# A change to a kernel

A Trainium2 kernel in raw Bass. Each change is traced through the code before it is run; then its result is given, and at the end why.

## The inputs

From the reference program:

~~~python
D_MODEL = 1024
BATCH = 1
SEQ = 1024
DEPTH = 1
CHUNK = 64
EPS = 1e-6
D_MIX = D_MODEL
CONV_K = 4
SSD_HEADS = 8
SSD_HEAD_DIM = 64
SSD_DIM = SSD_HEADS * SSD_HEAD_DIM
SSD_GROUPS = 2
SSD_STATE = 128
SSD_CONV_DIM = SSD_DIM + 2 * SSD_GROUPS * SSD_STATE
ATT_HEADS = 4
ATT_KV_HEADS = 2
ATT_HEAD_DIM = 64
ATT_DIM = ATT_HEADS * ATT_HEAD_DIM
ATT_KV_DIM = ATT_KV_HEADS * ATT_HEAD_DIM
WINDOW = 128
WIN_CHUNKS = WINDOW // CHUNK
GDN_HEADS = 4
GDN_HEAD_K = 64
GDN_HEAD_V = 64
GDN_KDIM = GDN_HEADS * GDN_HEAD_K
GDN_DIM = GDN_HEADS * GDN_HEAD_V
GDN_CONV_DIM = 2 * GDN_KDIM + GDN_DIM
FF = ((8 * D_MODEL // 3 + 255) // 256) * 256
IN_SIZES = (ATT_DIM, ATT_KV_DIM, ATT_KV_DIM,
            SSD_DIM, SSD_CONV_DIM, SSD_HEADS,
            GDN_CONV_DIM, GDN_DIM, GDN_HEADS, GDN_HEADS)
IN_COLS = sum(IN_SIZES)
GRID_W = 64
HEAD_DIM = 64
N_Q_HEADS = 8
N_KV_HEADS = 2
GQA_GROUP = N_Q_HEADS // N_KV_HEADS
ATTN_WIDTH = N_Q_HEADS * HEAD_DIM
Q_BLOCK = 128
CHUNK_2 = 128
def setup_inputs(seed=0):
    out = dict(first_inputs(seed))
    for name, value in second_inputs(seed + 1).items():
        if name != "x":
            out[name + "_2"] = value
    return out
def setup_inputs(seed=0):
    import zlib
    import numpy as np
    out = dict(_drawn_inputs(seed))
    spreads = {}
    factors = {'attn_sinks': 64.0,
     'ssd_conv_b': 5.304,
     'gdn_dt_bias': 33.688,
     'gdn_norm_w': 3.557,
     'norm_gain_2': 3.81,
     'q_gain_2': 8.0,
     'k_gain_2': 8.0,
     'ln_v_gain_2': 8.0,
     'ln_v_bias_2': 33.575,
     'b_spatial_2': 8.0,
     'b_merge_2': 8.0,
     'gdn_A_log': 8.0}
    for name, (base, spread) in spreads.items():
        noise = np.random.default_rng([zlib.crc32(name.encode()), seed]).standard_normal(out[name].shape)
        drawn = base * np.exp(spread * noise) if base else spread * noise
        out[name] = __import__('jax').numpy.asarray(drawn.astype(out[name].dtype))
    for name, factor in factors.items():
        out[name] = (out[name] * factor).astype(out[name].dtype)
    return out
~~~

## The kernel

This version passes the check below. Parts that the changes do not touch are left out, as marked.

~~~python
from contextlib import ExitStack
from itertools import islice
import numpy as np
import concourse.bass as bass
from concourse import mybir
F32 = mybir.dt.float32
F32R = mybir.dt.float32r
BF16 = mybir.dt.bfloat16
I32 = mybir.dt.int32
ALU = mybir.AluOpType
ACT = mybir.ActivationFunctionType
AX = mybir.AxisListType.X
P = 128
T = 1024
NT = T // P
D = 1024
KD = D // P
# ... lines 18 to 24 left out
O2_Q, O2_K, O2_V, O2_GA, O2_U, O2_VI, O2_GB, O2_M = 0, 512, 640, 768, 1280, 1792, 2304, 2816
# ... lines 26 to 49 left out
def weight_units():
    ws, units = [], []
    def add(name, kt, row, pieces, kinds):
        ws.append((name, kt, row, pieces))
        for s, kind in enumerate(kinds):
            units.append(dict(w=len(ws) - 1, kt=kt, sub=s, kind=kind))
# ... lines 56 to 75 left out
    def gate(f):
# ... lines 77 to 84 left out
    for _, _, _, _, parts, _ in DOWN:
        for p in PAIRS:
            ws.append(("ffn_w_down", None, p, parts))
# ... lines 88 to 108 stand in the diff
DOWN = (
    ("M4", [(1, 1)], None, SUB, [(1, 0), (0, 0)], [(0, 0, None), (1, 0, None)]),
# ... lines 111 to 133 left out
def schedule(units):
    by = {u["kind"]: n for n, u in enumerate(units)}
# ... lines 136 to 139 left out
    def run(kinds, after=lambda kd: []):
        for kd in kinds:
            if kd not in begun:
                s.append(("unit", by[kd]))
            s.extend([x for d, x in late if d <= 0])
            late[:] = [(d - 1, x) for d, x in late if d > 0] + list(after(kd))
# ... lines 146 to 170 left out
    def at(kind, c, lv=None):
# ... lines 172 to 212 left out
    for m in range(pairs):
        nxt = m + 1 < pairs
        s += [("a2x", (m, 2))] + [("a2v", (m, 0)), ("a2x", (m, 3))] + exps(2 * m + 4) + [("a2v", (m, 1))] + scores(2 * m + 5)
        s += [("a2x", (m + 1, 0))] * nxt + [("a2v", (m, 2))] + [("a2x", (m + 1, 1))] * nxt
# ... lines 217 to 237 stand in the diff
    s += tk("wo2", (1, 2, 1), (1, 3, 1)) + [("final", 1)]
    return s
def products_of(item):
    kind, a = item
    made = {"sa": ["bc0", "bc1"], "rk": ["kT", "qT"], "rj": ["kq0", "kq1"]}
    if kind in made:
# ... lines 244 to 253 left out
def build_program(nc, a, out):
    ws, units = weight_units()
    unit_of = {u["kind"]: n for n, u in enumerate(units)}
# ... lines 257 to 262 left out
    for it in sched:
# ... lines 264 to 267 left out
    for it in sched:
        kind, j = it
# ... lines 270 to 300 left out
        before = sorted({bank_last[b] for b in range(b0, b0 + width) if b in bank_last})
# ... lines 302 to 308 left out
    for x, it in enumerate(sched):
        kind, j = it
        if kind in ("unit", "half"):
# ... lines 312 to 322 left out
    for it in sched:
        kind, j = it
        if kind in ("unit", "half", "tk"):
# ... lines 326 to 347 left out
        jobs.append(dict(key=key, slot=s0, user=user, freed=[jobs[x]["user"] for x in freed]))
# ... lines 349 to 361 left out
    for it in sched:
# ... lines 363 to 394 left out
    for it in sched:
# ... lines 396 to 401 left out
    z_dram = nc.dram_tensor("z_spill", [T, 768], F32).ap()
    x1_dram = nc.dram_tensor("x1_spill", [T, D], F32).ap()
# ... lines 404 to 409 stand in the diff
        def sem(name):
            return ctx.enter_context(nc.semaphore(name))
        def sbuf(name, shape, kb, dt=F32):
            return nc.alloc_sbuf_tensor_at(name, [P] + list(shape), dt, offset=SBUF_BASE + int(kb * 1024), align_bytes=8)
        hT = [sbuf("h_hi", [KD, T], 0, F32R), sbuf("h_lo", [KD, T], 32, F32R)]
# ... lines 415 to 427 left out
        cols = sbuf("cols", [112], 106)
# ... lines 429 to 451 left out
        av = sbuf("av", [1 + NT, P], 189)
# ... lines 453 to 459 left out
        cacc = [sbuf(f"cacc{i}", [T], 200.5 + 4 * i) for i in range(2)]
        zst = sbuf("zst", [2, 4, P], 208.5)
        sm = [sbuf(f"sm{i}", [NT, 16], 212.5 + 0.5 * i) for i in range(6)]
# ... lines 463 to 519 left out
        bsum = [m1, m4, m3, ca]
# ... lines 521 to 525 left out
        aoT = sbuf("aoT", [4, T], 108)
# ... lines 527 to 529 left out
        st2 = [sbuf(f"st2_{i}", [T], 180 + 4 * i) for i in range(2)]
        st2q = [sbuf(f"st2q_{i}", [T], 108 + 4 * i) for i in range(2)]
# ... lines 532 to 537 left out
        qkg = sbuf("qkg", [2, 64], 216.5)
        Pb = [sbuf(f"Pb{i}", [T], 180 + 4 * i) for i in range(4)]
# ... lines 540 to 560 stand in the diff
        fgb = sbuf("fgb", [D], 172)
        G = [ctx.enter_context(nc.psum_tensor(f"gemm{i}", [P, T], F32)) for i in range(2)]
        S = [ctx.enter_context(nc.psum_tensor(f"side{i}", [P, 512], F32)) for i in range(4)]
        con_loaded, rest_loaded, small_loaded = sem("con_loaded"), sem("rest_loaded"), sem("small_loaded")
        x_loaded = [sem(f"x_loaded{i}") for i in range(NT)]
        raw_loaded = [sem(f"raw_loaded{i}") for i in range(4)]
        w_split = sem("w_split")
        pool_hi = sem("pool_hi")
        gemm_done = [sem(f"gemm_done{i}") for i in range(4)]
        gemm_read = [sem(f"gemm_read{i}") for i in range(4)]
        side_done = [sem(f"side_done{i}") for i in range(4)]
        side_read = [sem(f"side_read{i}") for i in range(4)]
        act_step, dve_step = sem("act_step"), sem("dve_step")
        N = {k: sem(k) for k in (
            "init_done", "ss_ready", "diag_ready", "hi_ready", "conv_acc", "conv_act", "sm_abs", "sm_exp", "inv_done", "x_exp",
            "sm_arg", "beta_ready", "da_ready", "eacs_ready", "prep_done", "att_max", "att_exp", "rec_kb",
            "rec_vn", "rec_S", "mix_ssd", "mix_gdn", "gated", "sq_gdn", "kbv_ready", "resid_done", "d_hi", "d_low", "d_sum", "d_used", "d_copied", "w_sum_v", "rope_done", "gb_used",
# ... lines 578 to 589 stand in the diff
                             "out_stored"))
        def gemm_bank(n):
            b0, end = gemm_use[n][:2]
            return G[b0 // 2][:] if end > b0 else G[b0 // 2][:, b0 % 2 * 512:b0 % 2 * 512 + 512]
        def unit_done(eng, n):
            kd = units[n]["kind"] if not isinstance(n, tuple) else (None,)
            if isinstance(n, tuple) and n[0] == "dm":
                _, i, x = n
# ... lines 598 to 643 left out
        def gemm_product(eng, n):
            eng.wait_ge(gemm_done[gemm_use[n][1]], gemm_use[n][2])
        def gemm_consumed(eng, n):
            eng.wait_ge(gemm_read[gemm_use[n][1]], gemm_use[n][2])
# ... lines 648 to 663 left out
        def mul_weight(j):
            if j[0] == "dm":
                w = job_raw(j)[0]
                op = DOWN[j[1]][3]
                return raw_quarter(w, 0), None if op is None else raw_quarter(w, 1), op
            w = units[j[0]]["w"]
# ... lines 670 to 677 stand in the diff
            return [hT[x][:, r, t] for x in range(2)]
        def comb_of(q, k):
            b11, b12, b21, b22 = (hfull[:, k + 4 * i, 512 * t:512 * t + 512] for i in range(2) for t in range(2))
            x, y, op = [(b11, b22, ALU.add), (b21, b11, ALU.subtract), (b12, b22, ALU.subtract), (b21, b22, ALU.add), (b11, b12, ALU.add)][q]
# ... lines 682 to 686 left out
        def comb_low(eng, q, k):
            eng.wait_ge(N["comb_hi"], 4 * (1, 0, 2, 3, 4).index(q) + k + 1)
            _, _, _, x, dst = comb_of(q, k)
# ... lines 690 to 695 stand in the diff
        def weight_sum(eng, ops, step, who, n, begun):
            if n not in sum_of or sum_of[n]["who"] != who or n in begun:
# ... lines 698 to 706 left out
        def weight_low(eng, ops, who, n):
# ... lines 708 to 712 left out
            ops.tensor_tensor(quarter(wlo, slot), x, quarter(whi, slot), ALU.subtract).then_inc(w_split, 1)
# ... lines 714 to 720 left out
        def side_consumed(eng, key):
            p = prod[key]
            eng.wait_ge(side_read[p % 4], p // 4 + 1)
        class Steps:
# ... lines 725 to 731 left out
            def frees(self, ins, key):
                p = prod[key]
                ins.then_inc(side_read[p % 4], 1)
                self.eng.wait_ge(side_read[p % 4], p // 4 + 1)
# ... lines 736 to 740 left out
            def frees_gemm(self, ins, n):
                ins.then_inc(gemm_read[gemm_use[n][1]], 1)
                self.eng.wait_ge(gemm_read[gemm_use[n][1]], gemm_use[n][2])
# ... lines 744 to 746 left out
        def hslice(c):
            return slice(c * P, (c + 1) * P)
# ... lines 749 to 754 left out
        def mix_gain(k):
            c = None if k < 2 else 102 + k if k < 6 else 108
            return None if c is None else cols[:, c:c + 1]
        def over(ap, m):
# ... lines 759 to 765 stand in the diff
            if r is not None and (r, 0) in prod:
                p = prod[r, 1 if (r, 1) in prod else 0]
                eng.wait_ge(side_done[p % 4], p // 4 + 1)
        tok_items = {"convT", "zT", "avT", "viT", "q2T"}
# ... lines 770 to 796 left out
        def _(sp):
            def load_weights(w):
                name, kt, row, pieces = ws[w]
                if w >= 4:
                    sp.wait_ge(w_split, raw_free[w - 4])
                if kt is None:
                    for q, (m, n) in enumerate(pieces):
                        src = a[name][(2 * row + m) * P:(2 * row + m + 1) * P, 512 * n:512 * n + 512]
                        sp.dma_start(raw[w % 4][:, 512 * q:512 * q + 512], src).then_inc(raw_loaded[w % 4], 16)
                    return
                src = a[name].rearrange("(k p) n -> p k n", p=P)
                dst = raw[w % 4][:].rearrange("p (k n) -> p k n", k=kt)
                o = 0
                for c0, width in pieces:
                    sp.dma_start(dst[:, :, o:o + width], src[:, row:row + kt, c0:c0 + width]).then_inc(raw_loaded[w % 4], 16)
                    o += width
            def load_z(c):
                if c >= 2:
                    sp.wait_ge(N["gated"], c - 1)
                else:
                    sp.wait_ge(z_out[0], 16 * 6)
# ... lines 818 to 849 left out
            for w in range(2, len(ws)):
                if w == rec_weight:
# ... lines 852 to 866 left out
                    for i in range(2):
                        src = x_blocks[i].rearrange("(g b) (i n) -> (b i) g n", b=4, i=32)
                        dst = qkv[:, :, P * i:P * i + P].rearrange("p c (h n) -> p c h n", h=4)
# ... lines 870 to 873 left out
                if w in (down0 + 5, down0 + 12):
                    part = int(w == down0 + 12)
                    if part == 0:
                        sp.wait_ge(f_out, 16 * len(spilled))
                    gemm_product(sp, (last_up, 6 if part else 4))
                    for key, n in sorted(spilled.items(), key=lambda x: x[1]):
                        if n // 8 == part:
                            sp.dma_start(f_at[key][:], f_dram[n]).then_inc(f_in[part], 16)
                load_weights(w)
            sp.wait_ge(out_stored, 16 * NT)
        @block.gpsimd
        def _(pool):
            step = Steps(pool, N["pool_step"])
            gp = nc.gpsimd
            begun = set()
            split_hi = [0]
            def split(n):
# ... lines 891 to 904 left out
                hi, lo = whi[slot // 2], wlo[slot // 2]
                gp.tensor_scalar(hi[:], raw[key % 4][:], 1.0, 0.0, ALU.mult, ALU.add).then_inc(pool_hi, 1)
                split_hi[0] += 1
                pool.wait_ge(pool_hi, split_hi[0])
                gp.tensor_tensor(lo[:], raw[key % 4][:], hi[:], ALU.subtract).then_inc(w_split, 1)
# ... lines 910 to 912 left out
            for it in sched:
# ... lines 914 to 922 left out
                elif kind == "dsq" and j != (1, 1):
                    t, h = j
                    pool.wait_ge(gain_loaded, 32)
                    for pair in range(2):
# ... lines 927 to 932 stand in the diff
                        side_consumed(pool, (it, k))
                        step(gp.tensor_tensor(hT[1][:, k, t], hfull[:, k, t], hT[0][:, k, t], ALU.subtract), "low_ready")
# ... lines 935 to 981 left out
        def _(pe):
# ... lines 983 to 990 left out
            def unit(n, halves=(0, 1)):
# ... lines 992 to 1000 left out
                hi = whi[slot // 2][:].rearrange("p (k n) -> p k n", k=kt)
                lo = wlo[slot // 2][:].rearrange("p (k n) -> p k n", k=kt)
# ... lines 1003 to 1016 left out
            def down(i, x):
# ... lines 1018 to 1024 left out
                for c in range(4):
# ... lines 1026 to 1031 left out
                    for y in blocks:
                        f = ring[(ND * i + y) % 4]
                        slot = jobs[job_of["dm", i, y]]["slot"]
                        hi, lo = quarter(whi, slot), quarter(wlo, slot)
# ... lines 1036 to 1044 left out
            def tokens(name, h, j, hf):
# ... lines 1046 to 1049 left out
                hi, lo = (x[slot // 2][:].rearrange("p (k n) -> p k n", k=2) for x in (whi, wlo))
                if h == 0:
# ... lines 1052 to 1054 left out
                    else:
                        pe.wait_ge(N["yT_lo"], 2 * j + 2)
# ... lines 1057 to 1074 left out
            def mul(j):
# ... lines 1076 to 1078 left out
                hi, lo = (quarter(x, slot).rearrange("p (k n) -> p k n", k=4) for x in (whi, wlo))
                o = gemm_bank(j)
# ... lines 1081 to 1087 stand in the diff
                last.then_inc(gemm_done[gemm_use[j][1]], 1)
            def transposed(it, blocks):
# ... lines 1090 to 1374 left out
        def _(act):
# ... lines 1376 to 1382 left out
            def z_store(it, hf):
                j = it[1]
                dst = z_dram[hf * 512:hf * 512 + 512, hslice(j)].rearrange("(c p) n -> p c n", p=P)
                act.dma_start(dst, zst[:, hf]).then_inc(z_out[hf], 16)
# ... lines 1387 to 1391 left out
            def unit(n):
# ... lines 1393 to 1420 left out
                elif kind == "ak":
                    gemm_product(act, n)
                    step(af(akT[0:64, 0, P:], g[0:64, :], ACT.Copy))
                    step.frees_gemm(af(akT[64:P, 1, P:], g[64:P, :], ACT.Copy), n)
                elif kind == "gate":
                    gemm_product(act, n)
# ... lines 1427 to 1445 stand in the diff
                    unit_done(act, u)
# ... lines 1447 to 1455 left out
            def block_hi(n):
# ... lines 1457 to 1464 left out
                x, y, _ = down_blocks(n)
# ... lines 1466 to 1478 left out
            def mul(j):
                n, i = j
                kind, before = units[n]["kind"][0], mul_before[0]
# ... lines 1482 to 1488 stand in the diff
                        x = units[n]["kind"][1] // 2, m, int(t.start > 0)
# ... lines 1490 to 1492 left out
                if i in (0, 1, 3):
                    if before is not None:
# ... lines 1495 to 1500 stand in the diff
                        step.frees_gemm(af(dst, gemm_bank(j), ACT.Copy), j)
                    else:
                        step(af(dst, gemm_bank(j), ACT.Copy), "t_copied")
# ... lines 1504 to 1514 left out
            for it in sched:
# ... lines 1516 to 1526 left out
                elif kind == "comb":
# ... lines 1528 to 1531 left out
                    for k in range(4):
                        if j in (2, 4):
                            act.wait_ge(N["comb_add"], 4 * (j == 4) + k + 1)
                        else:
                            act.wait_ge(N["comb_sum"], 4 * (1, 0, 3).index(j) + k + 1)
                        _, _, _, x, dst = comb_of(j, k)
# ... lines 1538 to 1586 left out
                elif kind == "mx":
                    for k in range(KD):
                        b = side_product(act, (it, k))
                        dst = hT[0][:, k, j * 512:j * 512 + 512]
# ... lines 1591 to 1691 left out
                elif kind == "load":
# ... lines 1693 to 1702 left out
                    elif j in (8, 9):
                        r = j - 8
                        act.wait_ge(N["d_sum"], block_sums.index(ND * (3, 5)[r] + ND - 1) + 1)
# ... lines 1706 to 1724 left out
                    elif j == 3:
                        side_consumed(act, (("a2t", NT - 1), 0))
                        side_product(act, (("a2v", (NT * 4 - 1, 0)), 0))
                        act.dma_start(wsr[:], a["w_spatial_2"].rearrange("g i j -> i g j")).then_inc(ln_loaded, 16)
                        src = a["b_spatial_2"]
                        for h in range(2):
                            act.dma_start(bsp[64 * h:64 * h + 64], bass.AP(src.tensor, src.offset + h * P, [[0, 64], [2 * P, 4], [1, P]])).then_inc(ln_loaded, 16)
                        for i, name in enumerate(("ln_v_gain_2", "ln_v_bias_2")):
                            src = a[name]
                            act.dma_start(lnp[:, i, :], bass.AP(src.tensor, src.offset, [[0, P], [1, 512]])).then_inc(ln_loaded, 16)
# ... lines 1735 to 1740 stand in the diff
                elif kind == "q2B":
                    if j == 4:
                        act.wait_ge(x2_out[0], 16)
                        act.wait_ge(x2_out[1], 16)
                    for n in range(4):
                        t = slice(n % 2 * 512, n % 2 * 512 + 512)
                        b = side_product(act, (it, n))
                        dst = qp[:, 2 * j + n // 2, t] if j < 4 else kp[:, n // 2, 0, t]
                        step(af(dst, b[:], ACT.Copy), "hi_ready")
                elif kind == "v2T":
                    for h in range(2):
                        b = side_product(act, (it, h))
                        dst = vp[:, 4 * h:4 * h + 4].rearrange("p c k (s d) -> p c k s d", s=2)[:, :, :, 0, :]
# ... lines 1754 to 1774 left out
                elif kind == "a2v" and j[1] == 3:
                    key = ("a2v", (j[0], 0)), 0
                    if j[0] >= 2:
                        side_product(act, (("a2o", j[0] - 2), 0))
# ... lines 1779 to 1792 stand in the diff
                        if c % 2 == 0:
# ... lines 1794 to 1801 left out
        def _(dve):
# ... lines 1803 to 1819 left out
            def low(dst, b, hi, key=None, gain=None):
                hi_count[0] += 1
                dve.wait_ge(N["hi_ready"], hi_count[0])
                if gain is None:
                    ins = v.tensor_tensor(dst, b, hi, ALU.subtract)
                else:
                    ins = v.scalar_tensor_tensor(out=dst, in0=b, scalar=gain, in1=hi, op0=ALU.mult, op1=ALU.subtract)
# ... lines 1827 to 1831 left out
            def residual(r, c):
                src, dst = (mo, acc)[r][:, c, :], norm_row(r + 1, c)
# ... lines 1834 to 1840 left out
            def unit(n):
# ... lines 1842 to 1851 left out
                elif kind == "up":
                    gemm_consumed(dve, unit_of["gate", j])
# ... lines 1854 to 1879 stand in the diff
                before = 4 * pairs_before(n)
                def add(dst, x, op, last):
                    ins = v.tensor_tensor(dst, x, b, op)
                    if last:
                        step.frees_gemm(ins, j)
                    else:
                        step(ins)
# ... lines 1887 to 1892 stand in the diff
                        add(sg[m][:, t], x, ALU.add, True)
                        return
                    add(dst, x, ALU.add, True)
                    dve.wait_ge(N["sg_ready"], before + (2, 4, 5, 6).index(i) + 1)
                    x = p, m, int(t.start > 0)
                    f = sg[m][:, t] if x in spilled else f_at[x][:]
# ... lines 1899 to 1904 stand in the diff
                    dve.wait_ge(N["t_copied"], copies[0])
                if i == 1:
                    gemm_consumed(dve, (n, 0))
# ... lines 1908 to 1942 left out
            def block_low(n):
# ... lines 1944 to 1946 left out
                x, y, _ = down_blocks(n)
# ... lines 1948 to 1950 left out
            def down_evict(i, c):
# ... lines 1952 to 1960 left out
                for t, h, op in adds:
                    x = acc[:, 4 * t + c, 512 * h:512 * h + 512]
                    ins = v.tensor_tensor(x, x, b, op)
# ... lines 1964 to 1974 left out
            for it in sched:
# ... lines 1976 to 2003 left out
                elif kind == "csum" and j in (0, 1, 3):
                    for k in range(4):
                        comb_source(dve, j, k)
                        x, y, op, dst, _ = comb_of(j, k)
# ... lines 2008 to 2023 left out
                elif kind == "tk":
                    name, h, x, hf = j
                    part = slice(512 * h, 512 * h + 512)
                    for c in range(4 * hf, 4 * hf + 4) if x == 3 else ():
# ... lines 2028 to 2032 left out
                        else:
                            if (h, c) == (0, 0):
                                dve.wait_ge(x2_in, 32)
                            ins = v.tensor_tensor(ob[:, c, part], b, x2[:, c, part], ALU.add)
# ... lines 2037 to 2158 left out
                elif kind == "ao":
                    b = side_product(dve, (it, 0))
                    for p in range(2):
                        o = atts[:, j, :].rearrange("p (k q d) -> p q k d", k=2, q=2)[:, p]
                        s = b[:, 0:256].rearrange("p (k q d) -> p q k d", k=2, q=2)[:, p]
                        ins = v.tensor_tensor(o, s, widen(aden[:, 2 * p:2 * p + 2], 64), ALU.mult)
# ... lines 2165 to 2315 left out
                elif kind == "a2o":
# ... lines 2317 to 2321 left out
                    step.frees(v.tensor_tensor(h64(ot[:, h * 64:h * 64 + P]), b[:, 0:256].rearrange("p (h n) -> p h n", h=2)[:, :, 0:64],
                                               widen(a2r[:], 64), ALU.mult), (it, 0))
# ... lines 2324 to 2344 stand in the diff
                    row_norms(j, "rs_ready")
# ... lines 2346 to 2365 left out
~~~

## The check

Each version is built for the chip and then run in the instruction-level simulator with its race detector on. The run must end, and the outputs must be finite and agree with the reference within bounds. A version can fail by a data race, a semaphore race, a deadlock, NaN or inf, wrong values, a read of memory that it has not written, or a refusal by the build. The simulator fills memory that was never written with NaN and refuses most reads of bytes that still belong to an earlier tile. The race detector takes semaphore waits and drains, with what follows from them, as order. Queue order serves between TensorE's matmuls and transposes, except in the row-tile case below; on another engine it does not order a compute instruction's write after an earlier compute instruction's read, whatever the distance. It also counts as data races, when nothing orders them, two engines on one PSUM bank and 32-partition quadrant, reads included; two matmuls from different row tiles of one tiling mode into one bank and quadrant; and two Pool instructions in which different Q7 cores both read or both write the same 16 partitions, the cores being counted from each operand's start partition. A wait on an engine's compute instruction covers its earlier compute instructions. Most reads of SBUF or PSUM bytes last written under another tensor's name are refused, padding included.

## Change 1, to the kernel above

~~~diff
--- before.py
+++ after.py
@@ -88,21 +88,24 @@
     add("w_in_2", 8, 0, [(O2_K, 128)], [("q2", 4)])
     for j in range(4):
         add("w_in_2", 8, 0, [(O2_Q + 128 * j, 128)], [("q2", j)])
-    add("w_in_2", 8, 0, [(O2_V, 128)], [("v2", 0)])
-    add("w_in_2", 8, 0, [(O2_GA, 128)], [("ga", 0)])
-    for o, kind in ((O2_VI, "vi"), (O2_GA, "ga"), (O2_U, "u2"), (O2_GB, "gb")):
-        for j in range(kind == "ga", 4):
-            add("w_in_2", 8, 0, [(o + 128 * j, 128)], [(kind, j)])
+    def second(kind, j):
+        o = {"v2": O2_V, "ga": O2_GA, "vi": O2_VI, "u2": O2_U, "gb": O2_GB, "sga": O2_M, "sgb": O2_M + 1024}[kind]
+        add("w_in_2", 8, 0, [(o + 128 * j, 128)], [(kind, j)])
+    for kind, j in [("v2", 0), ("ga", 0)] + [("vi", j) for j in range(4)] + [("ga", 1), ("u2", 0), ("u2", 1)]:
+        second(kind, j)
+    for kind, j in MERGED:
+        second(kind, j)
+        second(kind, j + 1)
     for j in range(0, 8, 2):
-        for s in range(2):
-            add("w_in_2", 8, 0, [(O2_M + 128 * (j + s), 128)], [("sga", j + s)])
-        for s in range(2):
-            add("w_in_2", 8, 0, [(O2_M + 1024 + 128 * (j + s), 128)], [("sgb", j + s)])
         add("w_proj_attn_2", 4, 0, [(128 * j, 256)], [("ya", j), ("ya", j + 1)])
         add("w_proj_gmlp_2", 4, 0, [(128 * j, 256)], [("yb", j), ("yb", j + 1)])
     token_major("w_out_2", "wo2")
     return ws, units
 NORMED = (3, 6, 7)
+MERGED = [("u2", 2), ("gb", 0), ("gb", 2), ("ga", 2)] + [(kind, j) for j in (6, 4, 2, 0) for kind in ("sga", "sgb")]
+SIGS = [m for m in MERGED if m[0] in ("sga", "sgb")]
+STORED = 5
+RELOADS = (("sga", 2, 3), ("sga", 4, 0), ("sgb", 4, 1), ("sga", 6, 3), ("sgb", 6, 2))
 EXTRA = {("wo", (1, 2)): 4, ("wo", (1, 3)): 6}
 MUL = (0, 3, 1, 2, 4, 6, 5)
 ADD, SUB = ALU.add, ALU.subtract
@@ -217,21 +220,26 @@
         s += [("a2v", (m, 3))] + exps(2 * m + 5) + scores(2 * m + 6)
         s += [("a2t", m // 4 - 1)] * (m % 4 == 0 and m > 0) + [("a2o", m)]
     s += [("a2t", NT - 1), ("load", 3)]
-    run([("vi", j) for j in range(4)], lambda kd: [(0, ("viT", kd[1]))])
+    for j in range(4):
+        run([("vi", j)], lambda kd: [(0, ("viT", kd[1]))])
+        s += [("c2", j)] * (j < 3)
     run([("ga", 1)], lambda kd: [(0, ("ln", 0))])
-    run([("ga", 2), ("ga", 3)])
-    run([("u2", j) for j in range(4)])
-    run([("gb", 0)], lambda kd: [(0, ("sp", c)) for c in range(4)])
-    run([("gb", 1)], lambda kd: [(0, ("sp", c)) for c in range(4, 8)])
-    run([("gb", 2), ("gb", 3)])
-    s.append(("split4", 0))
+    run([("u2", 0), ("u2", 1)])
+    s += [("sp", 0), ("sp", 1), ("c3", 0), ("sp", 2), ("sp", 3), ("sp", 4), ("c3", 1), ("sp", 5), ("sp", 6), ("sp", 7)]
+    for kd in MERGED:
+        for i in range(7):
+            s += [("mul", (by[kd], i))]
+            if kd == MERGED[-1]:
+                s += [("split4", 0)] * (i == 2) + [("split4", 1)] * (i == 4)
+    s.append(("sig", 0))
     for j in range(0, 8, 2):
-        run([("sga", j), ("sga", j + 1), ("sgb", j), ("sgb", j + 1)])
-        s += [("splity", k) for k in range(6 * (j == 6))]
         run([("ya", j), ("ya", j + 1)])
+        s += [("sig", 1)] * (j == 0) + [("sig", 3)] * (j == 2)
         for x in (j, j + 1):
             run([("yb", x)])
-            s += [("splity", x)] * (j == 6)
+            s += [("splity", x - 1)] * (x > 0)
+        s += [("sig", 2)] * (j == 0) + [("sig", 4)] * (j == 2)
+    s.append(("splity", 7))
     s.append(("load", 4))
     s += tk("wo2", *((h, x, hf) for h, x, hf in ((0, 0, 0), (0, 0, 1), (0, 1, 0), (0, 1, 1), (0, 2, 0), (0, 2, 1), (0, 3, 0), (0, 3, 1))))
     s += tk("wo2", (1, 0, 0), (1, 0, 1), (1, 1, 0), (1, 1, 1), (1, 2, 0), (1, 3, 0)) + [("final", 0)]
@@ -404,6 +412,7 @@
     x2_dram = nc.dram_tensor("x2_spill", [T, D], F32).ap()
     a_blocks = nc.dram_tensor("a_blocks", [NT, 4, 4, 32, 32], F32).ap()
     f_dram = nc.dram_tensor("f_spill", [16, P, 512], F32).ap()
+    sig_dram = nc.dram_tensor("sig_spill", [STORED, P, 2 * T], F32).ap()
     x_blocks = nc.dram_tensor("x_blocks", [2, P, 1024], F32).ap()
     ctx = ExitStack()
     with ctx:
@@ -540,21 +549,25 @@
         PT = [[sbuf(f"PT{i}_{k}", [512], 196 + 4 * i + 2 * k, F32R) for k in range(2)] for i in range(4)]
         ot = sbuf("ot", [512], 212)
         ovt = [sbuf(f"ovt{i}", [256], 214 + i) for i in range(2)]
-        uT = sbuf("uT", [4, T], 124)
-        vv = sbuf("vv", [NT, 512], 140)
-        gaT = sbuf("gaT", [3, T], 156)
+        cmb2 = [[sbuf(f"cmbs{q}_{i}", [4, 512], 124 + 16 * q + 8 * i, F32R) for i in range(2)] for q in range(3)]
+        hF = [x[:].bitcast(F32) for x in hT]
+        vist = [sbuf(f"vist{i}", [T], 188 + 4 * i) for i in range(2)]
+        wt = [sbuf("wt0", [512], 210), sbuf("wt1", [512], 220)]
+        vv = sbuf("vv", [NT, 512], 172)
+        vm = vv[:].rearrange("p c (i n) -> p c i n", i=4)
+        uT = sbuf("uT", [4, T], 188)
         gaT0 = sbuf("gaT0", [T], 218.75)
-        wsr = sbuf("wsr", [8, P], 188)
-        wsT = sbuf("wsT", [8, P], 192)
-        bsp = sbuf("bsp", [4, P], 196)
-        lnp = sbuf("lnp", [2, 512], 198)
-        lsq = sbuf("lsq", [512], 202)
-        gbt = sbuf("gbt", [T], 204)
-        spt = sbuf("spt", [4, P], 208)
-        atT = [sbuf("at_hi", [4, T], 140, F32R), sbuf("at_lo", [4, T], 156, F32R)]
-        gmT = [sbuf("gm_hi", [4, T], 172, F32R), sbuf("gm_lo", [4, T], 188, F32R)]
-        yT = sbuf("yT", [KD, T], 108)
-        sig = [[sbuf(f"sig{i}{k}", [T], 204 + 4 * (2 * i + k)) for k in range(2)] for i in range(2)]
+        gaT1 = sbuf("gaT1", [T], 212)
+        wsr = sbuf("wsr", [8, P], 196)
+        lnp = sbuf("lnp", [2, 512], 200)
+        wsT = sbuf("wsT", [8, P], 204)
+        bsp = sbuf("bsp", [4, P], 208)
+        lsq = sbuf("lsq", [512], 220)
+        quads = [sbuf(f"quad{i}", [2, T], (204, 172, 180, 212)[i]) for i in range(4)]
+        quad_of = {kd: (n - 1) % 3 for n, kd in enumerate(MERGED) if n > 0}
+        atT = [sbuf("at_hi", [4, T], 124, F32R), sbuf("at_lo", [4, T], 108, F32R)]
+        gmT = [sbuf("gm_hi", [4, T], 140, F32R), sbuf("gm_lo", [4, T], 188, F32R)]
+        yt = [sbuf(f"yt{i}", [T], 156 + 4 * i) for i in range(4)]
         ob = sbuf("ob", [NT, D], 108)
         x2 = sbuf("x2", [NT, D], 140)
         sqf = sbuf("sqf", [512], 204)
@@ -578,12 +591,15 @@
             "mean_done", "ln_done", "a2_max", "split_hi", "split_lo", "y_done", "yT_hi", "yT_lo", "final_done",
             "ga_gated", "pt_used", "fold_ready", "tok_sq", "kx_ready", "ed_ready", "o_summed", "sq_ssd",
             "ssd_rs", "gdn_rs", "pool_step", "sq_part", "rs_ready",
+            "c2_w", "c2_s", "c2_hi", "c2_lo", "c3_w", "c3_s", "c3_hi", "c3_lo", "quad_ready", "vm_used",
             "low_ready", "acc_gained", "comb_sum", "comb_add", "comb_hi", "comb_lo", "w_sum", "w_quarter_hi", "t_copied", "sg_ready", "f_made", "tok_used", "ob_sq", "ob_gained")}
         z_out = [sem(f"z_out{i}") for i in range(2)]
         z_in = [sem(f"z_in{i}") for i in range(2)]
         zg_in, a_out, a_in, x_out, x_in = (sem(x) for x in ("zg_in", "a_out", "a_in", "x_out", "x_in"))
         f_out, f_in = sem("f_out"), [sem(f"f_in{i}") for i in range(2)]
         x2_out = [sem(f"x2_out{i}") for i in range(2)]
+        sig_out = [sem(f"sig_out{i}") for i in range(STORED)]
+        sig_in = [sem(f"sig_in{i}") for i in range(len(RELOADS))]
         x1_out, x1_in = sem("x1_out"), [sem(f"x1_in{i}") for i in range(2)]
         res_loaded, gain_loaded, rope_loaded, ln_loaded, x2_in, out_stored = (
             sem(x) for x in ("res_loaded", "gain_loaded", "rope_loaded", "ln_loaded", "x2_in",
@@ -670,8 +686,13 @@
             a11, a12, a21, a22 = (raw_quarter(w + m, k) for m in range(2) for k in range(2))
             return [(a11, a22, ALU.add), (a21, a22, ALU.add), (a11, None, None), (a22, None, None), (a11, a12, ALU.add),
                     (a21, a11, ALU.subtract), (a12, a22, ALU.subtract)][MUL[j[1]]]
-        def mul_operand(i, k):
+        def mul_operand(i, k, second=False):
             p, lo, hi = MUL[i], slice(0, 512), slice(512, 1024)
+            if second and p in (0, 3, 2):
+                return [cmb2[(0, 3, 2).index(p)][x][:, k, :] for x in range(2)]
+            if second and p in (5, 6):
+                r, t = {5: (k, hi), 6: (4 + k, lo)}[p]
+                return [hT[1][:, r, t], hT[0][:, r, t]]
             if p in (0, 3, 2):
                 return [cmb[(0, 3, 2).index(p)][x][:, k, :] for x in range(2)]
             r, t = {1: (k, lo), 4: (4 + k, hi), 5: (k, hi), 6: (4 + k, lo)}[p]
@@ -690,6 +711,30 @@
             return eng.tensor_tensor(dst[1], x, dst[0], ALU.subtract)
         def raw_ready(eng, w):
             eng.wait_ge(raw_loaded[w % 4], 16 * sum(len(ws[x][3]) for x in range(w % 4, w + 1, 4)))
+        first_merged, last_merged = unit_of[MERGED[0]], unit_of[MERGED[-1]]
+        def pair_of(kd, k):
+            b11, b12, b21, b22 = ((k + 4 * i, slice(512 * t, 512 * t + 512)) for i in range(2) for t in range(2))
+            return [(b11, b22, ALU.add), (b21, b11, ALU.subtract), (b12, b22, ALU.subtract), (b21, b22, ALU.add), (b12, b11, ALU.add)][kd]
+        def merged_place(n, i):
+            m, t = mul_part((n, i))
+            kind, j = units[n]["kind"]
+            return uT[:, j + m, t] if kind == "u2" else quads[quad_of[kind, j]][:, m, t]
+        def merged_ready(eng, n, i):
+            eng.wait_ge(N["quad_ready"], 4 * MERGED.index(units[n]["kind"]) + (2, 4, 5, 6).index(i) + 1)
+        def stored_at(kind, j):
+            x = SIGS.index((kind, j - j % 2))
+            return x if x < STORED else None
+        def sig_place(kind, j):
+            for k, j0, q in RELOADS:
+                if (k, j0) == (kind, j - j % 2):
+                    return quads[q][:, j % 2, :]
+            return quads[quad_of[kind, j - j % 2]][:, j % 2, :]
+        def sig_ready(eng, kind, j):
+            for x, (k, j0, q) in enumerate(RELOADS):
+                if (k, j0) == (kind, j - j % 2):
+                    eng.wait_ge(sig_in[x], 16)
+                    return
+            merged_ready(eng, unit_of[kind, j - j % 2], 6)
         def mul_part(j):
             m, t = {2: (1, 0), 4: (0, 1), 5: (0, 0), 6: (1, 1)}[j[1]]
             return m, slice(512 * t, 512 * t + 512)
@@ -759,7 +804,7 @@
             return ap.unsqueeze(1).to_broadcast([P, m, ap.shape[1]])
         def stage_of(kd):
             m = stage_uses[kd][0]
-            bufs = {"conv": cacc, "sm": cacc, "z": cacc, "av": cacc, "q2": st2q, "v2": st2q}.get(kd[0], st2)
+            bufs = {"conv": cacc, "sm": cacc, "z": cacc, "av": cacc, "q2": st2q, "v2": st2q}.get(kd[0], vist)
             return m, bufs[m % 2]
         def stage_free(eng, m):
             r = stage_reader.get(m - 2)
@@ -927,6 +972,22 @@
                         pool.wait_ge(N["sq_part"], 16 + 8 * t + 4 * h + 2 * pair + 2)
                         x = acc[:, 4 * t + 2 * pair:4 * t + 2 * pair + 2, 512 * h:512 * h + 512]
                         step(gp.tensor_tensor(x, x, over(gbc2[:, 512 * h:512 * h + 512], 2), ALU.mult), "acc_gained")
+                elif kind == "c2":
+                    if j == 0:
+                        side_consumed(pool, (("a2t", NT - 1), 0))
+                        pool.wait_ge(N["ga_gated"], 1)
+                    for k in range(4):
+                        (r1, t1), (r2, t2), op = pair_of(j, k)
+                        if 4 * j + k >= 2:
+                            pool.wait_ge(N["c2_s"], 4 * j + k - 1)
+                        step(gp.tensor_tensor(wt[k % 2][:], hF[1][:, r1, t1], hF[1][:, r2, t2], op), "c2_w")
+                elif kind == "c3":
+                    gemm_product(pool, unit_of["u2", 1])
+                    for k in range(4):
+                        (r1, t1), (r2, t2), op = pair_of(3 + j, k)
+                        if 4 * j + k >= 2:
+                            pool.wait_ge(N["c3_s"], 4 * j + k - 1)
+                        step(gp.tensor_tensor(wt[k % 2][:], hF[1][:, r1, t1], hF[1][:, r2, t2], op), "c3_w")
                 elif kind == "norm" and j[0] == 1:
                     t = slice(512 * j[1], 512 * j[1] + 512)
                     for k in range(KD):
@@ -1081,7 +1142,11 @@
                 for k in range(4):
                     if j[0] == unit_of["gate", 2] and MUL[j[1]] not in (1, 4):
                         pe.wait_ge(N["comb_lo"], {3: 1, 0: 5, 2: 9, 6: 13, 5: 17}[MUL[j[1]]] + k)
-                    b = mul_operand(j[1], k)
+                    if j[0] == first_merged and MUL[j[1]] in (0, 3, 2):
+                        pe.wait_ge(N["c2_lo"], {0: 1, 3: 5, 2: 9}[MUL[j[1]]] + k)
+                    if j[0] == first_merged and MUL[j[1]] in (6, 5):
+                        pe.wait_ge(N["c3_lo"], {6: 1, 5: 5}[MUL[j[1]]] + k)
+                    b = mul_operand(j[1], k, units[j[0]]["kind"] in MERGED)
                     mm(o, hi[:, k, :], b[0], start=k == 0, stop=False)
                     mm(o, hi[:, k, :], b[1], start=False, stop=False)
                     last = mm(o, lo[:, k, :], b[0], start=False, stop=k == 3)
@@ -1427,19 +1492,8 @@
                     step.frees_gemm(af(sg[j % 2][:], g[:], ACT.Silu), n)
                 elif kind in ("ga", "u2"):
                     gemm_product(act, n)
-                    dst = uT[:, j, :] if kind == "u2" else gaT[:, j - 1, :] if j else gaT0[:]
+                    dst = uT[:, j, :] if kind == "u2" else gaT1[:] if j else gaT0[:]
                     step.frees_gemm(af(dst, g[:], ACT.Silu if kind == "ga" else ACT.Gelu_apprx_tanh), n)
-                elif kind == "gb":
-                    gemm_product(act, n)
-                    if j > 0:
-                        act.wait_ge(N["gb_used"], j)
-                    step.frees_gemm(af(gbt[:], g[:], ACT.Silu), n)
-                elif kind in ("sga", "sgb"):
-                    gemm_product(act, n)
-                    i = 0 if kind == "sga" else 1
-                    if j >= 2:
-                        act.wait_ge(N["y_done"], j - 1)
-                    step.frees_gemm(af(sig[i][j % 2][:], g[:], ACT.Sigmoid, bias=cols[:, 88 + 8 * i + j:89 + 8 * i + j]), n)
             def hi_of_quarter(n):
                 key, slot = jobs[n]["key"], jobs[n]["slot"]
                 for u in jobs[n]["freed"]:
@@ -1482,7 +1536,19 @@
                 def final(i):
                     m, t = mul_part((n, i))
                     count = 4 * pairs_before(n) + (2, 4, 5, 6).index(i) + 1
-                    if kind == "gate":
+                    if units[n]["kind"] in MERGED:
+                        j = units[n]["kind"][1]
+                        x = merged_place(n, i)
+                        gemm_consumed(act, (n, i))
+                        if kind in ("sga", "sgb"):
+                            c = 88 + 8 * (kind == "sgb") + j + m
+                            step(af(x, x, ACT.Sigmoid, bias=cols[:, c:c + 1]), "quad_ready")
+                            if i == 6 and stored_at(kind, j) is not None:
+                                y = stored_at(kind, j)
+                                act.dma_start(sig_dram[y], quads[quad_of[kind, j]][:].rearrange("p m n -> p (m n)")).then_inc(sig_out[y], 16)
+                        else:
+                            step(af(x, x, ACT.Gelu_apprx_tanh if kind == "u2" else ACT.Silu), "quad_ready")
+                    elif kind == "gate":
                         gemm_consumed(act, (n, i))
                         step(af(sg[m][:, t], sg[m][:, t], ACT.Silu), "sg_ready")
                     else:
@@ -1495,6 +1561,9 @@
                         gemm_consumed(act, (before, 4 if i == 3 else 2))
                     else:
                         act.wait_ge(N["comb_lo"], 12)
+                    if n == first_merged:
+                        act.wait_ge(N["c2_lo"], 12)
+                        act.wait_ge(N["c3_lo"], 8)
                     gemm_product(act, j)
                     dst = {0: m1, 1: m4, 3: m3}[i][:]
                     if i == 0:
@@ -1735,6 +1804,7 @@
                     elif j == 4:
                         gemm_consumed(act, unit_of["yb", 7])
                         gemm_consumed(act, unit_of["yb", 6])
+                        act.wait_ge(N["yT_lo"], 8)
                         act.dma_start(x2[:], x2_dram.rearrange("(c p) n -> p c n", p=P)).then_inc(x2_in, 16)
                         src = a["final_gain_2"]
                         act.dma_start(fgb[:], bass.AP(src.tensor, src.offset, [[0, P], [1, D]])).then_inc(x2_in, 16)
@@ -1779,14 +1849,41 @@
                     b = side_product(act, key)
                     step.frees(af(ovt[j[0] % 2][:], b[:, 0:256], ACT.Copy), key)
                 elif kind == "split4":
-                    act.wait_ge(N["ga_gated"], 4)
-                    act.wait_ge(N["gb_used"], 4)
-                    for k in range(8):
-                        step(af((atT if k < 4 else gmT)[0][:, k % 4, :], (aoT if k < 4 else uT)[:, k % 4, :], ACT.Copy), "split_hi")
+                    if j == 0:
+                        gemm_product(act, (last_merged, 0))
+                        act.wait_ge(N["ga_gated"], 6)
+                    else:
+                        gemm_product(act, (last_merged, 1))
+                        act.wait_ge(N["gb_used"], 8)
+                    for k in range(4):
+                        step(af((gmT if j else atT)[0][:, k, :], (uT if j else aoT)[:, k, :], ACT.Copy), "split_hi")
                 elif kind == "splity":
-                    gemm_product(act, unit_of["sgb", 7])
+                    if j == 0:
+                        gemm_product(act, (last_merged, 6))
                     act.wait_ge(N["y_done"], j + 1)
-                    step(af(hT[0][:, j, :], yT[:, j, :], ACT.Copy), "yT_hi")
+                    step(af(hT[0][:, j, :], yt[j % 4][:], ACT.Copy), "yT_hi")
+                elif kind == "c2":
+                    if j == 0:
+                        side_consumed(act, (("a2t", NT - 1), 0))
+                    for k in range(4):
+                        act.wait_ge(N["c2_s"], 4 * j + k + 1)
+                        step(af(cmb2[j][0][:, k, :], bsum[k][:], ACT.Copy), "c2_hi")
+                elif kind == "c3":
+                    for k in range(4):
+                        (r1, t1), _, _ = pair_of(3 + j, k)
+                        act.wait_ge(N["c3_s"], 4 * j + k + 1)
+                        step(af(hT[1][:, r1, t1], bsum[k][:], ACT.Copy), "c3_hi")
+                elif kind == "sig":
+                    k, j0, q = RELOADS[j]
+                    y = stored_at(k, j0)
+                    if j == 0:
+                        gemm_consumed(act, (last_merged, 6))
+                    elif j in (1, 3):
+                        gemm_consumed(act, unit_of["ya", 1 if j == 1 else 3])
+                    else:
+                        act.wait_ge(N["y_done"], 2 if j == 2 else 4)
+                    act.wait_ge(sig_out[y], 16)
+                    act.dma_start(quads[q][:].rearrange("p m n -> p (m n)"), sig_dram[y]).then_inc(sig_in[j], 16)
                 elif kind == "final":
                     act.wait_ge(N["rs_ready"], j + 1)
                     for c in range(4 * j, 4 * j + 4):
@@ -1854,26 +1951,54 @@
                     gemm_product(dve, n)
                     dve.wait_ge(x1_out, 32)
                     step.frees_gemm(v.tensor_tensor(f0[:, j, :], sg[j][:], g[:], ALU.mult), n)
-                elif kind == "ga" and j > 0:
-                    if j == 1:
-                        gemm_consumed(dve, unit_of["ga", 0])
-                        step(v.tensor_tensor(aoT[:, 0, :], aoT[:, 0, :], gaT0[:], ALU.mult), "ga_gated")
+                elif kind == "ga" and j == 1:
                     gemm_consumed(dve, n)
-                    step(v.tensor_tensor(aoT[:, j, :], aoT[:, j, :], gaT[:, j - 1, :], ALU.mult), "ga_gated")
-                elif kind == "gb":
-                    gemm_consumed(dve, n)
-                    gemm_consumed(dve, unit_of["u2", j])
-                    step(v.tensor_tensor(uT[:, j, :], uT[:, j, :], gbt[:], ALU.mult), "gb_used")
+                    step(v.tensor_tensor(aoT[:, 1, :], aoT[:, 1, :], gaT1[:], ALU.mult), "ga_gated")
                 elif kind == "ya":
-                    gemm_consumed(dve, unit_of["sga", j])
+                    sig_ready(dve, "sga", j)
                     gemm_product(dve, n)
-                    step.frees_gemm(v.tensor_tensor(yT[:, j, :], sig[0][j % 2][:], g[:], ALU.mult), n)
+                    if j >= 4:
+                        dve.wait_ge(N["yT_hi"], j - 3)
+                    step.frees_gemm(v.tensor_tensor(yt[j % 4][:], sig_place("sga", j), g[:], ALU.mult), n)
                 elif kind == "yb":
-                    gemm_consumed(dve, unit_of["sgb", j])
+                    sig_ready(dve, "sgb", j)
                     gemm_product(dve, n)
-                    step.frees_gemm(v.tensor_tensor(sig[1][j % 2][:], sig[1][j % 2][:], g[:], ALU.mult), n)
-                    step(v.tensor_tensor(yT[:, j, :], yT[:, j, :], sig[1][j % 2][:], ALU.add), "y_done")
+                    x = sig_place("sgb", j)
+                    step.frees_gemm(v.tensor_tensor(x, x, g[:], ALU.mult), n)
+                    step(v.tensor_tensor(yt[j % 4][:], yt[j % 4][:], x, ALU.add), "y_done")
             copies = [0]
+            def gated_by(n, i):
+                kind, j = units[n]["kind"]
+                m, t = mul_part((n, i))
+                merged_ready(dve, n, i)
+                dst = (aoT if kind == "ga" else uT)[:, j + m, t]
+                step(v.tensor_tensor(dst, dst, merged_place(n, i), ALU.mult), "ga_gated" if kind == "ga" else "gb_used")
+            def mixed(q, t):
+                if q < 2:
+                    gemm_consumed(dve, unit_of["u2", q])
+                else:
+                    merged_ready(dve, unit_of["u2", 2], 6)
+                x = uT[:, q, 512 * t:512 * t + 512].rearrange("p (c n) -> p c n", c=4)
+                step(v.tensor_tensor(x, x, vm[:, 4 * t:4 * t + 4, q, :], ALU.mult), "vm_used")
+            def gates(n, i):
+                x = MERGED.index(units[n]["kind"])
+                if x == 1:
+                    if i < 5:
+                        mixed(i - 1, 0)
+                        mixed(i - 1, 1)
+                    if i == 5:
+                        gated_by(n, 2)
+                    if i == 6:
+                        gated_by(n, 4)
+                elif x <= 4:
+                    if i == 1:
+                        gated_by(unit_of[MERGED[x - 1]], 5)
+                    if i == 2:
+                        gated_by(unit_of[MERGED[x - 1]], 6)
+                    if i == 4 and x < 4:
+                        gated_by(n, 2)
+                    if i == 6 and x < 4:
+                        gated_by(n, 4)
             def mul(j):
                 n, i = j
                 kind, b = units[n]["kind"][0], gemm_bank(j)
@@ -1887,6 +2012,13 @@
                 def final(dst, x):
                     m, t = mul_part(j)
                     p = units[n]["kind"][1] // 2
+                    if units[n]["kind"] in MERGED:
+                        if i == 2 and units[n]["kind"] in SIGS:
+                            y = SIGS.index(units[n]["kind"])
+                            if y >= 3:
+                                dve.wait_ge(sig_out[y - 3], 16)
+                        add(merged_place(n, i), x, ALU.add, True)
+                        return
                     if kind == "gate":
                         if i == 2 and spills_before(p):
                             dve.wait_ge(f_out, 16 * spills_before(p))
@@ -1899,6 +2031,8 @@
                     step(v.tensor_tensor(f, sg[m][:, t], dst, ALU.mult), "f_made")
                 if i == 0:
                     return
+                if units[n]["kind"] in MERGED[1:]:
+                    gates(n, i)
                 gemm_product(dve, j)
                 if i in (1, 3):
                     copies[0] += 1
@@ -2324,21 +2458,42 @@
                 elif kind == "a2t":
                     b = side_product(dve, (it, 0))
                     step.frees(v.tensor_copy(aoT[:, :, hslice(j)], b[:].rearrange("p (i n) -> p i n", i=4)), (it, 0))
+                elif kind == "load" and j == 3:
+                    gemm_consumed(dve, unit_of["ga", 0])
+                    step(v.tensor_tensor(aoT[:, 0, :], aoT[:, 0, :], gaT0[:], ALU.mult), "ga_gated")
+                elif kind == "c2":
+                    for k in range(5):
+                        if k < 4:
+                            (r1, t1), (r2, t2), op = pair_of(j, k)
+                            step(v.tensor_tensor(bsum[k][:], hF[0][:, r1, t1], hF[0][:, r2, t2], op))
+                            dve.wait_ge(N["c2_w"], 4 * j + k + 1)
+                            step(v.tensor_tensor(bsum[k][:], bsum[k][:], wt[k % 2][:], ALU.add), "c2_s")
+                        if k > 0:
+                            dve.wait_ge(N["c2_hi"], 4 * j + k)
+                            step(v.tensor_tensor(cmb2[j][1][:, k - 1, :], bsum[k - 1][:], cmb2[j][0][:, k - 1, :], ALU.subtract), "c2_lo")
+                elif kind == "c3":
+                    gemm_product(dve, unit_of["u2", 1])
+                    for k in range(5):
+                        if k < 4:
+                            (r1, t1), (r2, t2), op = pair_of(3 + j, k)
+                            step(v.tensor_tensor(bsum[k][:], hF[0][:, r1, t1], hF[0][:, r2, t2], op))
+                            dve.wait_ge(N["c3_w"], 4 * j + k + 1)
+                            step(v.tensor_tensor(bsum[k][:], bsum[k][:], wt[k % 2][:], ALU.add), "c3_s")
+                        if k > 0:
+                            (r1, t1), _, _ = pair_of(3 + j, k - 1)
+                            dve.wait_ge(N["c3_hi"], 4 * j + k)
+                            step(v.tensor_tensor(hT[0][:, r1, t1], bsum[k - 1][:], hT[1][:, r1, t1], ALU.subtract), "c3_lo")
                 elif kind == "sp":
-                    if j == 0:
-                        for q in range(4):
-                            gemm_consumed(dve, unit_of["u2", q])
                     b = side_product(dve, (it, 0))
-                    step.frees(v.tensor_tensor(spt[:], b[:].rearrange("p (i n) -> p i n", i=4), bsp[:], ALU.add), (it, 0))
-                    step(v.tensor_tensor(uT[:, :, hslice(j)], uT[:, :, hslice(j)], spt[:], ALU.mult))
+                    step.frees(v.tensor_tensor(vm[:, j], b[:].rearrange("p (i n) -> p i n", i=4), bsp[:], ALU.add), (it, 0))
                 elif kind == "split4":
-                    for k in range(8):
-                        dve.wait_ge(N["split_hi"], k + 1)
-                        d = atT if k < 4 else gmT
-                        step(v.tensor_tensor(d[1][:, k % 4, :], (aoT if k < 4 else uT)[:, k % 4, :], d[0][:, k % 4, :], ALU.subtract), "split_lo")
+                    for k in range(4):
+                        dve.wait_ge(N["split_hi"], 4 * j + k + 1)
+                        d = gmT if j else atT
+                        step(v.tensor_tensor(d[1][:, k, :], (uT if j else aoT)[:, k, :], d[0][:, k, :], ALU.subtract), "split_lo")
                 elif kind == "splity":
                     dve.wait_ge(N["yT_hi"], j + 1)
-                    step(v.tensor_tensor(hT[1][:, j, :], yT[:, j, :], hT[0][:, j, :], ALU.subtract), "yT_lo")
+                    step(v.tensor_tensor(hT[1][:, j, :], yt[j % 4][:], hT[0][:, j, :], ALU.subtract), "yT_lo")
                 elif kind == "final":
                     for c in range(4 * j, 4 * j + 4):
                         dve.wait_ge(N["ob_sq"], 8 + c + 1)
~~~

### Trace

1. Hunks in order.
 - Weights: `second`, `MERGED` pairs, `SIGS`, `STORED`, `RELOADS`.
 - Schedule: `c2`, `c3`, `sp`, seven `mul` per merged pair, `split4` halves, `sig`, `splity`.
 - DRAM: `sig_dram`.
 - SBUF map: `cmb2` 124-172 KiB, `vist` 188-196, `wt0` 210-212, `wt1` 220-222, `vv` 172-188, `uT` 188-204, `gaT1` 212-216, `wsr` 196, `lnp` 200, `wsT` 204, `bsp` 208, `lsq` 220-222, `quads` at 204/172/180/212, `atT` 124 and 108, `gmT` 140 and 188, `yt` 156-172.
 - Semaphores: `c2_*`, `c3_*`, `quad_ready`, `vm_used`, `sig_out`, `sig_in`.
 - Helpers: `mul_operand` gains `second`, plus `pair_of` and the merged and sig helpers. `stage_of` now gives `vist`.
 - Pool, PE, ACT and DVE bodies follow.

2. Operand algebra. `pair_of` 0,1,2 gives b11+b22, b21-b11, b12-b22. These match `(0, 3, 2).index(p)` in `cmb2`, and PE waits `{0: 1, 3: 5, 2: 9}` + k match the `c2_lo` order. For `c3`, j=0 forms b21+b22 and stores the high part at hT[1][4+k, lo] and the low part at hT[0][4+k, lo]. `mul_operand` for p=6 reads `(4 + k, lo)` as `[hT[1], hT[0]]`, high first. j=1 gives p=5 at `(k, hi)`. Products 1 and 4 need b11 and b22, which nothing overwrites. The algebra agrees.

3. Does `c3` overwrite hT while PE still uses it? DVE begins with `gemm_product(dve, unit_of["u2", 1])`, the last plain unit on hT. ACT writes hT[1] only after `c3_s`, which follows `c3_w`, so Pool has finished its read. No conflict here.

4. `quads`. `quad_of` is (n-1)%3: gb0→0, gb2→1, ga2→2, sga6→0, sgb6→1, sga4→2, sgb4→0, sga2→1, sgb2→2, sga0→0, sgb0→1. The first five SIGS are stored. Overwriting y=3 waits `sig_out[0]`, and y=7 waits `sig_out[4]`. Left live are sgb2 in 2, sga0 in 0 and sgb0 in 1. The reloads put sga2 in 3, sga4 in 0 after `ya` 1, sgb4 in 1 after `y_done` 2, sga6 in 3 after `ya` 3, and sgb6 in 2 after `y_done` 4. Every reload waits its `sig_out`, and the readers wait `sig_in`. Each has its own semaphore, as the DMA page of the Trainium skill advises for transfers in flight together.

5. Gating counts. `ga_gated`: one at `load` 3, one at ga 1, four from the merged ga pair, so 6, as `split4` 0 waits. `gb_used`: two pairs of four, so 8. `mixed(2, ·)` waits `merged_ready(u2 2, 6)`, count 4. For gb0, `mixed` runs at i=1..4, and `gated_by(n, 2)` follows at i=5, after uT rows 0 to 3 are multiplied. For ga2 (index 3), parts 5 and 6 are gated at sga6's i=1 and 2, since `x <= 4`. Counts hold.

6. Late overlays. `at_hi` covers `cmb2[0]`, last used by product i=0, and ACT waits `gemm_product(act, (last_merged, 0))`. `gm_hi` covers `cmb2[1]`, closed by the wait on (last_merged, 1). `at_lo` lies exactly on `aoT`, and `gm_lo` on `uT`: each DVE row subtract reads row k and writes row k after ACT's `split_hi`. `yt` covers `cmb2[2]` and is written after `ya` products. `x2` lands on `yt` only after `yT_lo` 8. ACT's call site for the last pair's final(6) is left out.

7. `vist`, `uT`, `vv`. `uT` rows 0 and 1 lie on `vist`. `viT` 3 is scheduled after ga 1 and before u2 0, so PE has read `vist` when u2 0's product is done. `vm` writes `vv[:, j]` only after sp j's side product. gb2's quad1 on `vv` comes after `mixed` on the same DVE. `uT` row 2, over `wsr` and `lnp`, comes with the merged u2 pair, after `ln` and `sp`.

8. `wt0` and `wt1` at `c2`. Pool waits `a2t` consumed, and `ga_gated` 1 before touching `gaT0`'s bytes (218.75-222.75). For g>=2 it waits `c2_s` g-1, which covers the reader of g-2. The last trip, g=11, waits `c2_s` 10, so the reads for g=10 and g=11 are not waited by Pool itself.

9. At `c3`, g=0 and g=1 have no `c3_s` wait; only `gemm_product(pool, unit_of["u2", 1])` stands before them. Does that cover DVE's c2 reads? PE's side ring needs old side reads from DVE: `viT` 2 and later follow `c2` 2 in DVE order, and if the `ln` item has PE products four places on, they wait for those. That is plausible, though the `viT` and `ln` bodies are left out.

10. Does it cover `lsq`? `lsq` is at 220 with 512 fp32, bytes 220-222 KiB, the very bytes of `wt1`. It is the `ln` scratch. Schedule: `run([("ga", 1)], ... ("ln", 0))` makes `ln` late, so the order is u2 0, `ln`, u2 1, `sp` 0, `sp` 1, `c3` 0. On PE, u2 1 needs its weights and a free gemm pair; alternating the two G tensors, that pair was last held by ga 1, whose ACT eviction precedes `ln`. The side ring in step 9 reaches reads made before `ln`, not the arithmetic of `ln`. So `gemm_done` for u2 1 can come while ACT or DVE is still inside `ln`.

11. Pool then writes `wt[1]` at g=1 with no wait on `ln_done`, on `sp`, or on the eviction of u2 1. ACT's eviction of u2 1 would stand after its `ln` work, but the wait is on the product, not on `gemm_consumed`. DVE and ACT reach `c3` in their own order; Pool does not. The engines are independent processors ordered only by semaphores, as the architecture page of the Trainium skill states. Unless Pool itself takes part in `ln` in lines left out, the scratch write and the `wt1` write are unordered.

12. `c2` against `lsq` the other way: ACT waits every `c2_s` before `ln`, and DVE reads `wt1` in its own completed steps. That direction is closed.

13. Weighing. The algebra, counts, spills and overlays hold where printed. The open place is Pool's second `c3` write onto `lsq`, held back only by `gemm_product` of u2 1; its certainty is limited because the engine that uses `lsq` is not printed. A race detector that takes semaphore waits and drains, with what follows from them, as order would report it before any value is compared. The forecast is a data race there, with a pass possible if hidden Pool waits in `ln` order it.

Verdict before the run: it fails with a data race (chance of passing: 45 in 100).

### Result

The version passed the check. It also gave the right result on a Trainium2 chip.

## Why change 1 passed

A near version failed with a data race:

~~~text
RaceCondition: Single-core race (core 0)
WRITE(m3_241) without proper synchronization with prior op READ(m3_241) which is DVE instruction #1767, but this WRITE is only synchronized with DVE instructions through #1766.
Prior Instruction I-25240 : DVE TensorTensor wait:S[c3_hi]>=7 out=[dt.float32r@h_hi_49_set+2560:[[8192, 128], [1, 512]]] in=[dt.float32@m3_241_set:[[512, 128], [1, 512]], dt.float32r@h_lo_50_set+2560:[[8192, 128], [1, 512]]] op=AluOpType.subtract  update:S[c3_lo]++1
[cut]
~~~

From that version to this one:

~~~diff
--- before.py
+++ after.py
@@ -1564,4 +1564,5 @@
                     if n == first_merged:
                         act.wait_ge(N["c2_lo"], 12)
+                        act.wait_ge(N["c3_lo"], 8)
                     gemm_product(act, j)
                     dst = {0: m1, 1: m4, 3: m3}[i][:]
~~~

`bsum = [m1, m4, m3, ca]` makes the `c3` sums share buffers with the merged products' temporaries, which ACT writes through `dst = {0: m1, 1: m4, 3: m3}[i][:]`. DVE's loop adds sum k and only then subtracts for k - 1. ACT's two `c3` items together wait for all eight `c3_s`. The eighth comes from the add at j = 1, k = 3 (the pass k = 4 has no add), so it covers the earlier low subtracts on `m1` and `m4`, but not the one on `m3` issued just after it.

The message fits: I-25240 waits `c3_hi` >= 7 and reads `m3`. Its output offset 2560 is row 2, column 512, which is j = 1, k - 1 = 2. The unordered write is synchronized through DVE #1766, likely that eighth `c3_s` add; the read is #1767. The writer is cut from the message; it is likely ACT's copy for i = 3 of the first merged pair.

`act.wait_ge(N["c3_lo"], 8)` under `if n == first_merged:` makes ACT wait for all eight low subtracts. `c2_lo` 12 covers only the `c2` readers. The deciding rule, from the check, is that semaphore waits and drains, with what follows from them, order the engines: a write needs such order after another engine's earlier read.

The trace in hindsight. Steps 10, 11 and 13 went wrong by raising "the scratch write and the `wt1` write are unordered" to a forecast. The overlap of `lsq` and `wt1` at 220 is real, but the trace took ACT or DVE to be the user of `lsq`, and took nothing else to order Pool, though the `ln` body is not printed. The run reported no race there, so the passing version does not have that fault in the simulator; the ordering line cannot be named from what is printed.

The place no step visited is the reuse of `bsum`. Step 3 closed the `hT` overwrite and did not ask who next writes `m1`, `m4` and `m3`. The printed `c3` loop, the `dst` line in ACT's `mul` and `act.wait_ge(N["c3_lo"], 8)` show both the risk and its closure. The counts in steps 2, 4 and 5 hold on recount. Step 7 has a slip in the map: each `uT` row is 4 KiB, so row 2 (196-200) lies over `wsr` alone and `lnp` (200-204) lies under row 3; both rows come with the merged u2 pair, so the slip does not change the order it argues.

To carry over. When a software-pipelined stage borrows another stage's scratch, check that the next writer waits on the last reader's count, not on a producer count that leaves the trailing reads uncovered.
